# A change to a kernel

A Trainium2 kernel in raw Bass. Each change is traced through the code before it is run; then its result is given, and at the end why.

## The inputs

From the reference program:

~~~python
D_MODEL = 1024
BATCH = 1
SEQ = 1024
DEPTH = 1
CHUNK = 64
Q_BLOCK = 128
D_PLE = 256
D_MIX = D_MODEL
RET_WIDTH = D_MIX // 2
RET_HEADS = 4
RET_HEAD_DIM = RET_WIDTH // RET_HEADS
MLA_HEADS = 4
MLA_NOPE_DIM = 128
MLA_ROPE_DIM = 64
MLA_V_DIM = (D_MIX - RET_WIDTH) // MLA_HEADS
MLA_QK_DIM = MLA_NOPE_DIM + MLA_ROPE_DIM
Q_LORA = 256
KV_LORA = 128
D_FF = -(-8 * D_MODEL // (3 * 256)) * 256
ROPE_BASE = 10000.0
RMS_EPS = 1e-6
GN_EPS = 1e-5
IN_SIZES = (RET_WIDTH, RET_WIDTH, RET_WIDTH, RET_WIDTH, Q_LORA, KV_LORA, MLA_ROPE_DIM)
IN_COLS = sum(IN_SIZES)
IN_SPLITS = tuple(int(v) for v in np.cumsum(IN_SIZES)[:-1])
kernel_name = "hybrid_retention_mla_block"
_drawn_inputs = setup_inputs
def setup_inputs(seed: int = 0) -> dict:
    key = jax.random.key(seed)
    ks = jax.random.split(key, 20)
    f32 = jnp.float32
    def w(k, shape, fan_in):
        return jax.random.normal(k, shape, f32) * (fan_in ** -0.5)
    def gain(k, shape):
        return 1.0 + 0.02 * jax.random.normal(k, shape, f32)
    start = jax.random.randint(ks[2], (BATCH, 1), 0, 4096, dtype=jnp.int32)
    positions = (start + jnp.arange(SEQ, dtype=jnp.int32)[None, :]).astype(jnp.int32)
    return {
        "x": jax.random.normal(ks[0], (BATCH, SEQ, D_MODEL), f32),
        "p": jax.random.normal(ks[1], (DEPTH, BATCH, SEQ, D_PLE), f32),
        "positions": positions,
        "mix_norm_g": gain(ks[3], (DEPTH, D_MODEL)),
        "w_in": w(ks[4], (DEPTH, D_MODEL, IN_COLS), D_MODEL),
        "q_norm_g": gain(ks[5], (DEPTH, Q_LORA)),
        "w_uq": w(ks[6], (DEPTH, Q_LORA, MLA_HEADS * MLA_QK_DIM), Q_LORA),
        "kv_norm_g": gain(ks[7], (DEPTH, KV_LORA)),
        "w_ukv": w(ks[8], (DEPTH, KV_LORA, MLA_HEADS * (MLA_NOPE_DIM + MLA_V_DIM)), KV_LORA),
        "w_o": w(ks[9], (DEPTH, D_MIX, D_MODEL), D_MIX),
        "ffn_norm_g": gain(ks[10], (DEPTH, D_MODEL)),
        "w_ffn_gate": w(ks[11], (DEPTH, D_MODEL, D_FF), D_MODEL),
        "w_ffn_up": w(ks[12], (DEPTH, D_MODEL, D_FF), D_MODEL),
        "w_ffn_down": w(ks[13], (DEPTH, D_FF, D_MODEL), D_FF),
        "ple_norm_g": gain(ks[14], (DEPTH, D_MODEL)),
        "w_ple_gate": w(ks[15], (DEPTH, D_MODEL, D_MODEL), D_MODEL),
        "w_ple_proj": w(ks[16], (DEPTH, D_PLE, D_MODEL), D_PLE),
        "final_norm_g": gain(ks[17], (D_MODEL,)),
    }
def setup_inputs(seed=0):
    import zlib
    import numpy as np
    out = dict(_drawn_inputs(seed))
    spreads = {}
    factors = {'mix_norm_g': 3.549,
     'q_norm_g': 8.0,
     'kv_norm_g': 8.0,
     'ffn_norm_g': 4.538,
     'ple_norm_g': 8.0,
     'final_norm_g': 2.872}
    for name, (base, spread) in spreads.items():
        noise = np.random.default_rng([zlib.crc32(name.encode()), seed]).standard_normal(out[name].shape)
        drawn = base * np.exp(spread * noise) if base else spread * noise
        out[name] = __import__('jax').numpy.asarray(drawn.astype(out[name].dtype))
    for name, factor in factors.items():
        out[name] = (out[name] * factor).astype(out[name].dtype)
    return out
~~~

## The kernel

This version passes the check below. Parts that the changes do not touch are left out, as marked.

~~~python
from contextlib import ExitStack
import numpy as np
import concourse.bass as bass
from concourse import mybir
F32 = mybir.dt.float32
F32R = mybir.dt.float32r
I32 = mybir.dt.int32
U16 = mybir.dt.uint16
ALU = mybir.AluOpType
ACT = mybir.ActivationFunctionType
AXX = mybir.AxisListType.X
P = 128
S = 1024
D = 1024
T = S // P
K = D // P
CHUNK = 64
HEADS = 4
HD = 128
ROPE = 64
QL, KVL = 256, 128
MLA_IN = QL + KVL + ROPE
QK = HD + ROPE
FF = 2816
GROUP = 2
NG = FF // P // GROUP
PLE = 256
HALF = 512
EPS, GN_EPS = 1e-6, 1e-5
SCALE = float(QK) ** -0.5
MASKED = -3.0e38
TWO_PI = 2.0 * np.pi
PI_A = 6.28125
PI_B = float(np.float32(np.floor((TWO_PI - PI_A) * 2.0 ** 18) / 2.0 ** 18))
PI_C = float(TWO_PI - PI_A - PI_B)
ROUND = 1.5 * 2.0 ** 23
C_IDENT, C_INV, C_DEC = 0, P, P + 64
C_KDEC = C_DEC + HEADS * P
C_CDEC = C_KDEC + HEADS
C_END = C_CDEC + HEADS
def shape_tables():
    table = np.zeros((P, C_END), np.float32)
    table[:, C_IDENT:C_IDENT + P] = np.eye(P)
    half = HD // 2
    scaled = np.float32(-np.log(10000.0)) * np.arange(half, dtype=np.float32) / np.float32(half)
    table[:, C_INV:C_INV + half] = np.exp(scaled)
    log_g = np.log1p(-np.exp2(-5.0 - np.arange(HEADS)))
    i = np.arange(P)
    query_decay = np.zeros((P, HEADS * P), np.float32)
    for h in range(HEADS):
        seen = (i[:, None] // CHUNK) <= (i[None, :] // CHUNK)
        decay = np.exp(log_g[h] * np.abs(i[:, None] - i[None, :])) * seen * HD ** -0.5
        table[:, C_DEC + h * P:C_DEC + (h + 1) * P] = decay
        table[:, C_KDEC + h] = np.exp(log_g[h] * (P - 1.0 - i)) * HD ** -0.5
        table[:, C_CDEC + h] = np.exp(log_g[h] * P)
        query_decay[:, h * P:(h + 1) * P] = np.exp(log_g[h] * (i + 1.0))[None, :]
    return table, query_decay
def build(nc, t_in, out):
    ctx = ExitStack()
    with ctx:
        def sb(name, shape, dt=F32):
            return ctx.enter_context(nc.sbuf_tensor(name, shape, dt))
        def sem(name):
            return ctx.enter_context(nc.semaphore(name))
        X = sb("X", [P, T * D])
        HTH = sb("HTH", [P, K, S], F32R)
        HTL = sb("HTL", [P, K, S], F32R)
        WF = sb("WF", [P, 20480], F32R)
        RAW = sb("RAW", [P, 4096])
        TMP = sb("TMP", [P, 4096])
        TAB = sb("TAB", [P, 2, T, 64])
        CST = sb("CST", [P, C_END])
        GB = sb("GB", [P, D])
        GC = sb("GC", [P, QL + KVL])
        POS = sb("POS", [P, T], I32)
        POSF = sb("POSF", [P, T])
        NEGH = sb("NEGH", [P, 16])
        PIH = sb("PIH", [P, 1])
# ... lines 79 to 84 stand in the diff
        COS, SIN = TAB[:, 0], TAB[:, 1]
        JUNK = TAB[:, :, :, :].rearrange("p a t n -> p (a t n)")
        RET = X[:, 0:T * HALF].rearrange("p (t n) -> p t n", t=T)
        CKV = X[:, T * HALF:2 * T * HALF].rearrange("p (t n) -> p t n", t=T)
        VALL = CKV
        QDEC = GB[:, HALF:2 * HALF]
        def tmp(a, n):
            return TMP[:, a:a + n]
        def bank(b, n=HALF):
            return PS[:, b, 0:n]
        class Norm:
            def __init__(self, name, rows=True, turned=True, split=True):
                self.squares = sem(name + "_squares")
                self.rstd = sem(name + "_rstd")
                if rows:
                    self.normed = sem(name + "_normed")
                if turned:
                    self.turned = sem(name + "_turned")
                if split:
                    self.hi = sem(name + "_hi")
                    self.lo = sem(name + "_lo")
        n_mix, n_ple = Norm("mix", rows=False, turned=False), Norm("ple", rows=False)
        n_ffn, n_out = Norm("ffn", split=False), Norm("final", turned=False, split=False)
        s_att = sem("s_att")
        s_e = [sem(f"s_e{i}") for i in range(4)]
        s_ident, s_const, s_gain, s_gk = sem("s_ident"), sem("s_const"), sem("s_gain"), sem("s_gk")
        s_warm, w_even_hi, w_even_lo = sem("s_warm"), sem("w_even_hi"), sem("w_even_lo")
        s_x = [sem(f"s_x{i}") for i in range(4)]
        s_raw = [sem(f"s_raw{i}") for i in range(4)]
        s_rawb = [sem(f"s_rawb{i}") for i in range(4)]
        w_hi, w_lo = sem("w_hi"), sem("w_lo")
        s_setup, s_tab, s_sin = sem("s_setup"), sem("s_tab"), sem("s_sin")
        lat_done, ckv_out = sem("lat_done"), sem("ckv_out")
        lat_rstd, lat_rows, lat_rope = sem("lat_rstd"), sem("lat_rows"), sem("lat_rope")
        def big(slot, part, k, n=HALF):
            a = slot * 8192 + part * 4096 + k * HALF
            return WF[:, a:a + n]
        def raw(m):
            return RAW[:, (m % 4) * 1024:(m % 4) * 1024 + 1024]
        M_LAT, M_RET, M_WO1, M_FFN = 0, 4, 20, 24
        M_PLE = M_FFN + NG * 6
        def arrived(eng, m, more=0):
            eng.wait_ge(s_raw[m % 4], 16 * (m // 4 + 1) + more)
        def split_hi(e, m, dst, src, more=0):
            arrived(e, m, more * 4)
            nc.scalar.copy(dst, src).then_inc(w_hi, 1)
        def split_lo(e, m, dst, hi, src, more=0):
            e.wait_ge(w_hi, m + 1 + more)
            nc.vector.tensor_tensor(dst, src, hi.bitcast(F32), ALU.subtract).then_inc(w_lo, 1)
        def granule_hi(e, g, c, m):
            a = g * 8192 + c * 1024
            split_hi(e, m, WF[:, a:a + 1024], raw(m))
        def granule_lo(e, g, c, m):
            a = g * 8192 + c * 1024
            split_lo(e, m, WF[:, a + 4096:a + 5120], WF[:, a:a + 1024], raw(m))
        def gained_hi(dst, src, gain):
            return nc.scalar.activation(dst, src, ACT.Copy, scale=gain)
        def gained_lo(dst, src, hi, gain):
            return nc.vector.scalar_tensor_tensor(dst, src, gain, hi.bitcast(F32), ALU.mult, ALU.subtract)
        def mixed_hi(gains, g, c, src, n=HALF):
            for i in range(2):
                a = g * 8192 + c * 1024 + i * HALF
                last = gained_hi(WF[:, a:a + n], src[:, i * n:i * n + n], gains[:, 2 * c + i:2 * c + i + 1])
            last.then_inc(w_hi, 1)
        def mixed_lo(gains, g, c, src, n=HALF):
            for i in range(2):
                a = g * 8192 + c * 1024 + i * HALF
                last = gained_lo(WF[:, a + 4096:a + 4096 + n], src[:, i * n:i * n + n], WF[:, a:a + n],
                                 gains[:, 2 * c + i:2 * c + i + 1])
            last.then_inc(w_lo, 1)
        def product(dst, tile, slot, n=HALF, before=None):
            tok = slice(tile * P, tile * P + P)
            for k in range(K):
                if before:
                    before(k)
                w_h, w_l = big(slot, 0, k, n), big(slot, 1, k, n)
                nc.tensor.matmul(dst, HTH[:, k, tok], w_h, start=(k == 0), stop=False)
                nc.tensor.matmul(dst, HTH[:, k, tok], w_l, start=False, stop=False)
                last = nc.tensor.matmul(dst, HTL[:, k, tok], w_h, start=False, stop=(k == K - 1))
            return last
        def words_of(x):
            return x.bitcast(U16).rearrange("p (n b) -> p b n", b=2)
        def halves(x):
            return x.rearrange("p (b n) -> p b n", b=2)
        def blocks(x):
            return x.rearrange("p (c n) -> p c n", n=P)
# ... lines 171 to 209 left out
        def sp_1(e):
# ... lines 211 to 238 left out
            sp_head_weights(e, 0, 0)
            turned(5)
            sp_head_weights(e, 0, 1)
            rows(3)
            turned(6)
            sp_head_weights(e, 0, 2)
            sp_head_weights(e, 0, 3)
# ... lines 246 to 345 left out
            link(nc.vector.tensor_scalar(turns, ang, 1.0 / TWO_PI, ROUND, ALU.mult, ALU.add))
            link(nc.vector.tensor_scalar(turns, turns, ROUND, None, ALU.subtract))
            link(nc.vector.scalar_tensor_tensor(ang, turns, -PI_A, ang, ALU.mult, ALU.add))
        N_FIRST, N_TAB = 5, 9
        def tables_act(e):
            e.wait_ge(s_tab, N_TAB)
            turns = tmp(1536, 512).rearrange("p (t n) -> p t n", t=T)
            nc.scalar.activation(SIN, COS, ACT.Sin).then_inc(s_sin, 1)
            e.wait_ge(s_sin, 1)
            nc.scalar.activation(COS, turns, ACT.Sin, bias=PIH[:, 0:1], scale=-1.0).then_inc(s_sin, 1)
        def dve_1(e):
            def weights_lo(c):
                e.wait_ge(w_hi, M_RET + c + 1)
                mixed_lo(GK, 0, c, raw(c))
            def low(t, k=0, n=K):
                e.wait_ge(n_mix.hi, 2 * t + (k + n) // 4)
                d = slice(t * P, t * P + P)
                nc.vector.tensor_tensor(HTL[:, k:k + n, d], rows_turned(t)[:, k:k + n], HTH[:, k:k + n, d].bitcast(F32),
                                        ALU.subtract).then_inc(n_mix.lo, n // 4)
            def slices(c):
                for i in range(2):
                    a = 8192 + c * 1024 + i * HALF
                    e.wait_ge(w_hi if i else w_even_hi, c + 1)
                    gained_lo(WF[:, a + 4096:a + 4096 + MLA_IN], raw(c)[:, i * MLA_IN:(i + 1) * MLA_IN],
                              WF[:, a:a + MLA_IN], GK[:, 2 * c + i:2 * c + i + 1]).then_inc(w_lo if i else w_even_lo, 1)
            low(0, 0, 4)
            slices(0)
            low(0, 4, 4)
            slices(1)
            slices(2)
            slices(3)
            low(1)
            for t in range(T):
                if t + 2 < T:
                    low(t + 2)
                if t == 2:
                    e.wait_ge(s_const, 16 * 4)
                if t in (3, 4):
                    tables_dve(e, t == 3)
                if 3 <= t <= 6:
                    weights_lo(t - 3)
                if t >= 2:
                    latent_rows(e, t - 2)
            for t in range(T - 2, T):
                latent_rows(e, t)
        def latents_rope(e):
            e.wait_ge(lat_rows, 3 * T)
            z = CKV[:, :, QL + KVL:MLA_IN].rearrange("p t (h n) -> p t h n", h=2)
            a4, b4 = (X[:, c:c + 512].rearrange("p (t h n) -> p t h n", t=T, h=2) for c in (3072, 3584))
            for x, table in ((a4, COS), (b4, SIN)):
                w = table[:, :, 0:64:2].unsqueeze(2).to_broadcast([P, T, 2, 32])
                nc.vector.tensor_tensor(x, z, w, ALU.mult).then_inc(lat_rope, 1)
            e.wait_ge(lat_rope, 2)
            nc.vector.tensor_tensor(z[:, :, 0], a4[:, :, 0], b4[:, :, 1], ALU.subtract).then_inc(lat_rope, 1)
            nc.vector.tensor_tensor(z[:, :, 1], a4[:, :, 1], b4[:, :, 0], ALU.add).then_inc(lat_rope, 1)
            e.wait_ge(lat_rope, 4)
            nc.vector.tensor_copy(CKV[:, :, MLA_IN:HALF], CKV[:, :, QL + KVL:MLA_IN]).then_inc(lat_rope, 1)
        def latent_rows(e, t):
            b = PS[:, LAT_AT[t]]
            e.wait_ge(n_mix.rstd, 2 * t + 2)
            e.wait_ge(ckv_out, 2 * t + 2)
            nc.vector.tensor_scalar(CKV[:, t, QL + KVL:MLA_IN], b[:, QL + KVL:MLA_IN], rstd_of(0, t), None,
                                    ALU.mult).then_inc(lat_rows, 1)
            e.wait_ge(lat_rstd, 4 * t + 4)
            for n, (a, b_end) in enumerate(((0, QL), (QL, QL + KVL))):
                nc.vector.scalar_tensor_tensor(CKV[:, t, a:b_end], b[:, a:b_end], ST[:, 32 + 2 * t + n:33 + 2 * t + n],
                                               GC[:, a:b_end], ALU.mult, ALU.mult).then_inc(lat_rows, 1)
        def idle_products(n):
            for _ in range(n):
                nc.tensor.matmul(bank(7, P), IDLE, IDLE, start=True, stop=True)
        def pe_1(e):
            e.wait_ge(s_setup, 1)
            idle_products(18)
            def first(k):
                if k == 4:
                    e.wait_ge(n_mix.lo, 2)
                e.wait_ge(w_lo if k % 2 else w_even_lo, k // 2 + 1)
            for t in range(T):
                e.wait_ge(n_mix.lo, 2 * t + 2 if t else 1)
                product(bank(LAT_AT[t], MLA_IN), t, 1, MLA_IN, first if t == 0 else None).then_inc(lat_done, 1)
# ... lines 426 to 431 stand in the diff
            return u % T < T - 1
        def states_before(u):
            return u - u // T
        gn_stats, gn_rstd, gn_rows, r_done = (sem("gn_stats"), sem("gn_rstd"),
                                                       sem("gn_rows"), sem("r_done"))
        NR = HEADS * T
        def Z(u):
            return tmp((u % 4) * 512, 512)
        AB = tmp(2048, 512)
        PT2 = [tmp(2560, 128), tmp(2688, 128)]
        ON = [tmp(2816, 128), tmp(2944, 128)]
        QKT = [tmp(3072, 256), tmp(3328, 256)]
        QDT = [tmp(3584, 128), tmp(3712, 128)]
        STATE = tmp(3840, 128)
        KD = [GB[:, c * P:c * P + P] for c in range(4)]
        B_T, B_S, B_KV = 0, 1, 3
        B_O = (2, 6)
        def sp_head_weights(e, h, c):
            w = t_in["w_in"][:, 0:4 * HALF].rearrange("(k p) (s c) -> p k s c", p=P, s=4)
            e.wait_ge(w_lo, 4 * h + c + 1)
# ... lines 452 to 467 stand in the diff
                e.wait_ge(w_lo, m0 + c - 3)
                for k in range(2):
                    e.dma_start(raw(m0 + c)[:, k * HALF:(k + 1) * HALF],
                                w[:, 2 * c + k, half * HALF:(half + 1) * HALF]).then_inc((s_rawb if k else s_raw)[c], 16)
        def spare(t, n=2):
            return RET[:, t:t + n, 3 * P:HALF].bitcast(U16).rearrange("p c (b n) -> p c b n", b=2)
        def latent_blocks(i):
            return CKV[:, i // 2, (i % 2) * 256:(i % 2) * 256 + 256].bitcast(U16).rearrange("p (c n b) -> p c b n", c=2, b=2)
        def latents_split(e, i):
            if i == 0:
                e.wait_ge(lat_rope, 5)
                e.wait_ge(lat_rows, 3 * T)
            nc.gpsimd.tensor_copy(spare(4), latent_blocks(i)).then_inc(lat_words, 1)
        def sp_latents(e, i):
            e.wait_ge(lat_words, 2 * i + 1)
            if i:
                e.wait_ge(lat_words, 2 * i)
            for c in range(2):
                e.dma_start_transpose(spare(6 + c, 1)[:, 0], spare(4 + c, 1)[:, 0].rearrange("p b n -> p (b n)")).then_inc(
                    lat_turned[c], 16)
        def latents_join(e, i):
            for c in range(2):
                e.wait_ge(lat_turned[c], 16 * (i + 1))
            nc.gpsimd.tensor_copy(latent_blocks(i), spare(6)).then_inc(lat_words, 1)
        def latents_hi(e, t):
            if t == 0:
                e.wait_ge(z_proj, NR - T)
            e.wait_ge(lat_words, 4 * t + 4)
            nc.scalar.copy(CT[0][:, :, t * P:t * P + P],
                           CKV[:, t].rearrange("p (k n) -> p k n", k=4)).then_inc(lat_hi, 1)
        def latents_lo(e, t):
            e.wait_ge(lat_hi, t + 1)
            d = slice(t * P, t * P + P)
            nc.vector.tensor_tensor(CT[1][:, :, d], CKV[:, t].rearrange("p (k n) -> p k n", k=4),
                                    CT[0][:, :, d].bitcast(F32), ALU.subtract).then_inc(lat_lo, 1)
        QUERY_BANK, VALUE_BANK = (4, 7) * 4, (5, 0) * 4
        TURN_BANK = (1, 2, 3, 6, 1, 6, 4, 7)
        def latent_queries(e, t):
            free, count = ((z_out, 2 * NR - 2), (a_w_lo, 2))[t] if t < 2 else (b_ab, 2 * t - 2)
            if t == 0:
                e.wait_ge(b_w_lo, 2)
            e.wait_ge(lat_lo, t + 1)
            e.wait_ge(free, count)
            tok = slice(t * P, t * P + P)
# ... lines 512 to 518 stand in the diff
        def rotary_turn(e, t):
            free, count = ((r_probs, NR), (gn_rows, NR - 1), (r_state, states_before(NR)), (gn_rows, NR),
                           (b_qr, 1), (b_qr, 4), (b_ab, 14), (b_ab, 16))[t]
            e.wait_ge(b_qs, t + 1)
            e.wait_ge(free, count)
            for h in range(HEADS):
                last = nc.tensor.transpose(PS[:, TURN_BANK[t], h * P:h * P + P], QS[t % 2][:, h * P:h * P + P], ident)
            last.then_inc(b_turn, 1)
        def rotary_products(e, t):
            e.wait_ge(b_q, t + 1)
            if t >= 2:
                e.wait_ge(b_rot, 2 * t - 2)
            z = bank(QUERY_BANK[t], 256).rearrange("p (g n) -> p g n", g=2 * HEADS)
            for x, table in ((QA[t % 2], COS), (QB[t % 2], SIN)):
                w = table[:, t, 0:64:2].unsqueeze(1).to_broadcast([P, 2 * HEADS, 32])
                nc.vector.tensor_tensor(x.rearrange("p (g n) -> p g n", g=2 * HEADS), z, w,
                                        ALU.mult).then_inc(b_ab, 1)
        def rotary_sums(e, t):
            a, b, q = (x[t % 2].rearrange("p (h i n) -> p h i n", h=HEADS, i=2) for x in (QA, QB, QRF))
            e.wait_ge(b_ab, 2 * t + 2)
            if t >= 2:
                e.wait_ge(b_qs, t - 1)
            nc.gpsimd.tensor_tensor(q[:, :, 0], a[:, :, 0], b[:, :, 1], ALU.subtract).then_inc(b_rot, 1)
            nc.gpsimd.tensor_tensor(q[:, :, 1], a[:, :, 1], b[:, :, 0], ALU.add).then_inc(b_rot, 1)
        def rotary_high(e, t, engine):
            e.wait_ge(b_rot, 2 * t + 2)
            if t == 0:
                e.wait_ge(qd_out, NR)
            elif t == 1:
                e.wait_ge(r_probs, NR)
            else:
                e.wait_ge(b_turn, t - 1)
            high = QS[t % 2].rearrange("p (h n) -> p h n", h=HEADS)[:, :, 0:64].bitcast(F32R)
            engine(high, QRF[t % 2].rearrange("p (h n) -> p h n", h=HEADS)).then_inc(b_qh, 1)
        def rotary_low(e, t):
            e.wait_ge(b_qh, t + 1)
            qs = QS[t % 2].rearrange("p (h n) -> p h n", h=HEADS)
            nc.vector.tensor_tensor(qs[:, :, 64:128], QRF[t % 2].rearrange("p (h n) -> p h n", h=HEADS), qs[:, :, 0:64],
                                    ALU.subtract).then_inc(b_qs, 1)
        def value_rows(e, t):
            e.wait_ge(b_v, t + 1)
            nc.scalar.copy(VALL[:, t], bank(VALUE_BANK[t])).then_inc(b_v_out, 1)
        def rotary_rows(e, t):
            e.wait_ge(b_turn, t + 1)
            nc.scalar.copy(QRA[:, :, t * P:t * P + P],
                           bank(TURN_BANK[t]).rearrange("p (h n) -> p h n", h=HEADS)).then_inc(b_qr, 1)
        def pe_2(e):
            e.wait_ge(s_ident, 16)
            for s in range(NR + 3):
                if s < 5:
                    e.wait_ge(lat_rows, 3 * (1, 3, 4, 6, 7)[s])
                if s < NR:
                    if s % T == 0:
                        e.wait_ge(w_lo, M_RET + 4 * (s // T + 1))
                    if s >= 2:
                        e.wait_ge(z_out, 2 * (s - 1))
                    def amid(k):
                        if k == 4:
                            query_weights(e, W_QK_AT.index(s - NR + T))
                    product(bank(4 + s % 2), s % T, s // T % 2,
                            before=amid if s - NR + T in W_QK_AT else None).then_inc(z_proj, 1)
                elif s == NR:
# ... lines 581 to 595 stand in the diff
                                     start=True, stop=True).then_inc(r_scores, 1)
                if s > NR:
                    latent_queries(e, s - NR + 1)
                    latent_values(e, s - NR + 1)
                u = s - 3
                if 0 <= u < NR:
                    e.wait_ge(r_probs, u + 1)
                    e.wait_ge(qd_out, u + 1)
                    e.wait_ge(rot, 3 * u + 3)
                    if u:
                        e.wait_ge(r_state, states_before(u))
                    if u >= 2:
                        e.wait_ge(gn_rows, u - 1)
                    V = Z(u)[:, 2 * P:3 * P]
                    last = nc.tensor.matmul(bank(B_O[u % 2], P), PT2[u % 2], V, start=True, stop=(u % T == 0))
                    if u % T:
                        last = nc.tensor.matmul(bank(B_O[u % 2], P), QDT[u % 2], STATE, start=False, stop=True)
                    if carried(u):
                        last = nc.tensor.matmul(bank(B_KV, P), KD[u % 4], V, start=True, stop=True)
                    last.then_inc(r_okv, 1)
                if s == NR:
                    latent_queries(e, 1)
                    latent_values(e, 1)
            rotary_turn(e, 0)
        def act_2(e):
            for s in range(NR + 1):
                if s - NR + T in W_QK_AT:
                    query_weights_hi(e, W_QK_AT.index(s - NR + T))
                if s < NR:
                    e.wait_ge(z_proj, s + 1)
                    if s >= 4:
                        e.wait_ge(r_done, s - 3)
                        e.wait_ge(r_okv, s - 3)
                    b = PS[:, 4 + s % 2]
                    r = rstd_of(0, s % T)
                    nc.scalar.activation(Z(s)[:, 0:3 * P], b[:, 0:3 * P], ACT.Copy, scale=r).then_inc(z_out, 1)
                    nc.scalar.activation(Z(s)[:, 3 * P:4 * P], b[:, 3 * P:4 * P], ACT.Silu, scale=r).then_inc(z_out, 1)
# ... lines 633 to 643 stand in the diff
                    if head:
                        e.wait_ge(z_proj, head * T)
                    arrived(e, M_RET + 4 + 4 * head + c)
                    e.wait_ge(s_rawb[c], 16 * (head + 2))
                    mixed_hi(GK, (head + 1) % 2, c, raw(c))
                if NR - T <= s < NR:
                    latents_hi(e, s - NR + T)
                    latent_weights_hi(e, s - NR + T)
            value_rows(e, 1)
        def pool_2(e):
            e.wait_ge(s_const, 16 * 4)
            for s in range(NR + 3):
                if s < NR:
                    z = Z(s)[:, 0:2 * P].rearrange("p (q h n) -> p q h n", q=2, h=2)
                    ab = AB.rearrange("p (x q h n) -> p x q h n", x=2, q=2, h=2)
                    e.wait_ge(rot_ab, 2 * s + 2)
                    nc.gpsimd.tensor_tensor(z[:, :, 0], ab[:, 0, :, 0], ab[:, 1, :, 1], ALU.subtract).then_inc(rot, 1)
# ... lines 661 to 666 stand in the diff
                    if carried(s):
                        nc.gpsimd.tensor_tensor(KD[s % 4], Z(s)[:, P:2 * P], dec.to_broadcast([P, P]),
                                                ALU.mult).then_inc(rot, 1)
                u = s - 3
                if 0 <= u < NR:
                    e.wait_ge(gn_stats, 2 * u + 2)
                    var, r = ST[:, 65:66], ST[:, 66:67]
                    nc.gpsimd.tensor_tensor(r, var, GNE[:, 0:1], ALU.add).then_inc(gn_rstd, 1)
                    e.wait_ge(gn_rstd, 2 * u + 1)
                    nc.gpsimd.tensor_tensor(r, r, NEGH[:, 0:1], ALU.pow).then_inc(gn_rstd, 1)
                    if s >= NR - 1:
                        rotary_sums(e, s - NR + 1)
                    e.wait_ge(gn_rows, u + 1)
                    head = u // T
                    nc.gpsimd.tensor_tensor(RET[:, u % T, head * HD:(head + 1) * HD], ON[u % 2],
                                            Z(u)[:, 3 * P:4 * P], ALU.mult).then_inc(r_done, 1)
                if 4 <= s < 4 + 2 * T:
# ... lines 684 to 689 stand in the diff
            for s in range(NR + 3):
                if s - NR + T in W_QK_AT:
                    query_weights_lo(e, W_QK_AT.index(s - NR + T))
                if s < NR:
                    z = Z(s)[:, 0:2 * P].rearrange("p (g n) -> p g n", g=4)
                    ab = AB.rearrange("p (x g n) -> p x g n", x=2, g=4)
                    e.wait_ge(z_out, 2 * s + 2)
                    if s:
                        e.wait_ge(rot, 3 * s - 1)
                    for x, table in enumerate((COS, SIN)):
                        w = table[:, s % T].unsqueeze(1).to_broadcast([P, 4, 64])
# ... lines 701 to 709 stand in the diff
                    nc.vector.tensor_tensor(QDT[u % 2], QKT[u % 2][:, 0:P], QDEC[:, head * P:head * P + P],
                                            ALU.mult).then_inc(qd_out, 1)
                u = s - 2
                if 0 <= u < NR:
                    e.wait_ge(r_scores, u + 1)
                    if u >= 2:
                        e.wait_ge(r_okv, u - 1)
                    col = C_DEC + u // T * P
                    nc.vector.tensor_tensor(PT2[u % 2], bank(B_S, P), CST[:, col:col + P], ALU.mult).then_inc(r_probs, 1)
                if NR - T <= s < NR:
                    latents_lo(e, s - NR + T)
                if s > NR:
                    rotary_low(e, s - NR - 1)
                u = s - 3
                if 0 <= u < NR:
                    e.wait_ge(r_okv, u + 1)
                    nc.vector.bn_stats(ST[:, 68:74], bank(B_O[u % 2], P)).then_inc(gn_stats, 1)
                    if u:
                        e.wait_ge(r_state, states_before(u))
                    e.wait_ge(gn_stats, 2 * u + 1)
                    if u % T and carried(u):
                        cross = CST[:, C_CDEC + u // T:C_CDEC + u // T + 1]
                        nc.vector.scalar_tensor_tensor(STATE, STATE, cross, bank(B_KV, P),
                                                       ALU.mult, ALU.add).then_inc(r_state, 1)
                    elif carried(u):
                        nc.vector.tensor_copy(STATE, bank(B_KV, P)).then_inc(r_state, 1)
                    nc.vector.bn_aggr(ST[:, 64:66], ST[:, 68:74]).then_inc(gn_stats, 1)
                    if s >= NR - 1:
                        rotary_products(e, s - NR + 1)
                    e.wait_ge(gn_rstd, 2 * u + 2)
                    if u >= 2:
                        e.wait_ge(r_done, u - 1)
                    nc.vector.tensor_scalar(ON[u % 2], bank(B_O[u % 2], P), ST[:, 64:65], ST[:, 66:67],
                                            ALU.subtract, ALU.mult).then_inc(gn_rows, 1)
                if s < NR - T and s % 2 == 0:
                    head, c = s // T, s % T // 2
                    if head:
                        e.wait_ge(z_proj, head * T)
                    e.wait_ge(w_hi, M_RET + 4 + 4 * head + c + 1)
                    mixed_lo(GK, (head + 1) % 2, c, raw(c))
                if NR - T <= s < NR:
                    latent_weights_lo(e, s - NR + T)
        lat_words = sem("lat_words")
        lat_turned = [sem("lat_turned0"), sem("lat_turned1")]
        lat_hi, lat_lo = sem("lat_hi"), sem("lat_lo")
        b_w, b_w_lo, b_v, b_v_out = sem("b_w"), sem("b_w_lo"), sem("b_v"), sem("b_v_out")
        b_q, b_ab, b_rot, b_qs, b_turn, b_qr = (sem("b_q"), sem("b_ab"), sem("b_rot"), sem("b_qs"),
                                                sem("b_turn"), sem("b_qr"))
        q_w, a_w, a_w_lo = sem("q_w"), sem("a_w"), sem("a_w_lo")
        b_qh, o_w_hi, o_w_lo = sem("b_qh"), sem("o_w_hi"), sem("o_w_lo")
        a_proj, a_hi, a_lo = sem("a_proj"), sem("a_hi"), sem("a_lo")
        a_scores, a_max, a_bias = sem("a_scores"), sem("a_max"), sem("a_bias")
        a_exp, a_prob, a_turn = sem("a_exp"), sem("a_prob"), sem("a_turn")
        a_pt, a_pv, a_o_hi, a_o_lo = sem("a_pt"), sem("a_pv"), sem("a_o_hi"), sem("a_o_lo")
        a_vh = sem("a_vh")
        a_turn_left, a_pt_left = sem("a_turn_left"), sem("a_pt_left")
        rt_turned, rt_hi, rt_lo = sem("rt_turned"), sem("rt_hi"), sem("rt_lo")
        CT = [WF[:, 0:4096].rearrange("p (k n) -> p k n", k=4), WF[:, 4096:8192].rearrange("p (k n) -> p k n", k=4)]
        WS = 16384
        WQ = [WF[:, WS + p * 1024:WS + p * 1024 + 1024].rearrange("p (h k n) -> p h k n", h=HEADS, k=2) for p in range(2)]
        WR = [WF[:, WS + 2048 + p * 1024:WS + 2560 + p * 1024].rearrange("p (k n) -> p k n", k=2) for p in range(2)]
        WV = [WF[:, WS + 2560 + p * 1024:WS + 3072 + p * 1024] for p in range(2)]
        QRA = HTH[:, 0:4]
        QT = [[HTL[:, 0], HTL[:, 1]], [HTL[:, 2], HTL[:, 3]]]
        KT = [CT[0][:, 2], CT[1][:, 2]]
        KR = [CT[0][:, 3], CT[1][:, 3]]
        QA, QB, QRF = ([RAW[:, a:a + 256], RAW[:, a + 256:a + 512]] for a in (2560, 3072, 3584))
        QS = [QDEC, CST[:, C_DEC:C_DEC + HALF]]
        PT = [tmp(2048, 1024), tmp(3072, 1024)]
        VH = GB[:, :].rearrange("p (t n) -> p t n", t=T)
        RAWU = RAW[:, 0:1024].rearrange("p (h k n) -> p h k n", h=HEADS, k=2)
        RAWK = RAW[:, 1024:1536].rearrange("p (h n) -> p h n", h=HEADS)
        RAWR = RAW[:, 1536:2048].rearrange("p (k n) -> p k n", k=2)
        RAWV = RAW[:, 2048:2560]
        RAWO = RAW[:, 2560:3584]
        def three(dst, pairs):
            for i, (a, b) in enumerate(pairs):
                for n, (x, y) in enumerate(((0, 0), (0, 1), (1, 0))):
                    last = nc.tensor.matmul(dst, a[x], b[y], start=(i + n == 0), stop=(i == len(pairs) - 1 and n == 2))
            return last
# ... lines 790 to 867 left out
        def pe_3a(e):
# ... lines 869 to 876 left out
            e.wait_ge(b_v_out, T - 1)
# ... lines 878 to 909 left out
        def pe_scores(e, n):
# ... lines 911 to 913 left out
            if n == 2:
                e.wait_ge(b_v_out, T)
# ... lines 916 to 1088 left out
        def pool_3b(e):
            e.wait_ge(b_v_out, T)
# ... lines 1091 to 1794 left out
        def ring_hi(e, u):
# ... lines 1796 to 1807 left out
            done, count = rows_arrived(u)
            e.wait_ge(done, count)
# ... lines 1810 to 2274 left out
~~~

## The check

Each version is built for the chip and then run in the instruction-level simulator with its race detector on. The run must end, and the outputs must be finite and agree with the reference within bounds. A version can fail by a data race, a semaphore race, a deadlock, NaN or inf, wrong values, a read of memory that it has not written, or a refusal by the build. The simulator fills memory that was never written with NaN and refuses most reads of bytes that still belong to an earlier tile.

## Change 1, to the kernel above

~~~diff
--- before.py
+++ after.py
@@ -79,6 +79,7 @@
         GNE = sb("GNE", [P, 1])
         ST = sb("ST", [P, 128])
         GK = sb("GK", [P, 3 * K])
+        QKW = sb("QKW", [P, 2 * P])
         PS = ctx.enter_context(nc.psum_tensor("PS", [P, 8, HALF], F32))
         ident = CST[:, C_IDENT:C_IDENT + P]
         X3 = X[:, :].rearrange("p (t n) -> p t n", t=T)
@@ -426,6 +427,7 @@
         z_proj, z_out = sem("z_proj"), sem("z_out")
         rot_ab, rot = sem("rot_ab"), sem("rot")
         qk_turned, qk_out, qd_out = sem("qk_turned"), sem("qk_out"), sem("qd_out")
+        qk_words, qk_dma = sem("qk_words"), sem("qk_dma")
         r_scores, r_probs, r_okv = sem("r_scores"), sem("r_probs"), sem("r_okv")
         r_state = sem("r_state")
         def carried(u):
@@ -452,16 +454,37 @@
             for k in range(2):
                 e.dma_start(RAW[:, c * 1024 + k * HALF:c * 1024 + (k + 1) * HALF].rearrange("p (s c) -> p s c", s=4),
                             w[:, 2 * c + k, :, h * HD:(h + 1) * HD]).then_inc((s_rawb if k else s_raw)[c], 16)
+        N_DMA = NR - T
+        QK_HALVES = QKW[:, :].bitcast(U16)
+        def qk_halves_t(u):
+            return Z(u)[:, 0:2 * P].bitcast(U16)
+        def qk_split(e, u):
+            e.wait_ge(rot, 3 * u + 2)
+            nc.gpsimd.tensor_copy(halves(QK_HALVES), words_of(Z(u)[:, 0:2 * P])).then_inc(qk_words, 1)
+        def sp_qk(e, u):
+            e.wait_ge(qk_words, 2 * u + 1)
+            e.wait_ge(rot, 3 * u + 3)
+            e.dma_start_transpose(blocks(qk_halves_t(u)), QK_HALVES).then_inc(qk_dma, 16)
+        def qk_join(e, u):
+            e.wait_ge(qk_dma, 16 * (u + 1))
+            if u >= 2:
+                e.wait_ge(r_scores, u - 1)
+                e.wait_ge(qd_out, u - 1)
+            nc.gpsimd.tensor_copy(words_of(QKT[u % 2]), halves(qk_halves_t(u))).then_inc(qk_words, 1)
+        def qk_ready(e, u):
+            if u < N_DMA:
+                e.wait_ge(qk_words, 2 * u + 2)
+            else:
+                e.wait_ge(qk_out, u - N_DMA + 1)
         def sp_retention(e):
             for c in range(4):
                 sp_head_weights(e, 1, c)
-            sp_head_weights(e, 2, 0)
-            sp_head_weights(e, 2, 1)
-            for i in range(2 * T):
-                sp_latents(e, i)
-                n = (i + 3) // 2
-                if i % 2 and n < 8:
-                    sp_head_weights(e, 2 + n // 4, n % 4)
+            for u in range(N_DMA):
+                sp_qk(e, u)
+                if 3 <= u < 3 + 2 * T:
+                    sp_latents(e, u - 3)
+                if u % 2 == 0 and u < 2 * T:
+                    sp_head_weights(e, 2 + u // T, u % T // 2)
         def sp_out_weights(e, half, m0, which):
             w = t_in["w_o"].rearrange("(k p) n -> p k n", p=P)
             for c in which:
@@ -512,7 +535,7 @@
             three(bank(QUERY_BANK[t], 256), [([CT[x][:, k, tok] for x in range(2)], [WR[y][:, k] for y in range(2)])
                                              for k in range(2)]).then_inc(b_q, 1)
         def latent_values(e, t):
-            free, count = ((z_out, 2 * NR), (qk_out, NR))[t] if t < 2 else (b_v_out, t - 1)
+            free, count = ((z_out, 2 * NR), (qk_out, NR - N_DMA))[t] if t < 2 else (b_v_out, t - 1)
             e.wait_ge(free, count)
             tok = slice(t * P, t * P + P)
             three(bank(VALUE_BANK[t]), [([CT[x][:, 2, tok] for x in range(2)], WV)]).then_inc(b_v, 1)
@@ -581,15 +604,15 @@
                     latent_queries(e, 0)
                     latent_values(e, 0)
                 u = s - 1
-                if 0 <= u < NR:
+                if N_DMA <= u < NR:
                     e.wait_ge(rot, 3 * u + 2)
-                    if u:
-                        e.wait_ge(qk_out, u)
+                    if u > N_DMA:
+                        e.wait_ge(qk_out, u - N_DMA)
                     nc.tensor.transpose(PS[:, B_T, 0:P], Z(u)[:, 0:P], ident)
                     nc.tensor.transpose(PS[:, B_T, P:2 * P], Z(u)[:, P:2 * P], ident).then_inc(qk_turned, 1)
                 u = s - 2
                 if 0 <= u < NR:
-                    e.wait_ge(qk_out, u + 1)
+                    qk_ready(e, u)
                     if u:
                         e.wait_ge(r_probs, u)
                     nc.tensor.matmul(bank(B_S, P), QKT[u % 2][:, P:2 * P], QKT[u % 2][:, 0:P],
@@ -633,11 +656,11 @@
                 else:
                     value_rows(e, 0)
                 u = s - 1
-                if 0 <= u < NR:
-                    e.wait_ge(qk_turned, u + 1)
-                    if u >= 2:
-                        e.wait_ge(r_scores, u - 1)
-                        e.wait_ge(qd_out, u - 1)
+                if N_DMA <= u < NR:
+                    e.wait_ge(qk_turned, u - N_DMA + 1)
+                    e.wait_ge(r_scores, u - 1)
+                    e.wait_ge(qd_out, u - 1)
+                    e.wait_ge(qk_words, 2 * N_DMA)
                     nc.scalar.copy(QKT[u % 2], bank(B_T, 2 * P)).then_inc(qk_out, 1)
                 if s < NR - T and s % 2 == 0:
                     head, c = s // T, s % T // 2
@@ -661,6 +684,10 @@
                     nc.gpsimd.tensor_tensor(z[:, :, 1], ab[:, 0, :, 1], ab[:, 1, :, 0],
                                             ALU.add).then_inc(rot, 1 if carried(s) else 2)
                     e.wait_ge(rot, 3 * s + 2)
+                    if 1 <= s <= N_DMA:
+                        qk_join(e, s - 1)
+                    if s < N_DMA:
+                        qk_split(e, s)
                     if s >= 4:
                         e.wait_ge(r_okv, s - 3)
                     dec = CST[:, C_KDEC + s // T:C_KDEC + s // T + 1]
@@ -684,6 +711,8 @@
                     latents_join(e, s - 4)
                 if 3 <= s < 3 + 2 * T:
                     latents_split(e, s - 3)
+        def decayed_at(s):
+            return [u for u in (s - 2, s - 1) if 0 <= u < NR and (u < N_DMA) == (u == s - 2)]
         def dve_2(e):
             e.wait_ge(s_sin, 2)
             e.wait_ge(s_const, 16 * 5)
@@ -701,9 +730,8 @@
                         nc.vector.tensor_tensor(ab[:, x], z, w, ALU.mult).then_inc(rot_ab, 1)
                 if s == 2:
                     latents_rope(e)
-                u = s - 1
-                if 0 <= u < NR:
-                    e.wait_ge(qk_out, u + 1)
+                for u in decayed_at(s):
+                    qk_ready(e, u)
                     if u >= 2:
                         e.wait_ge(r_okv, u - 1)
                     head = u // T
~~~

### Trace

1. Inventory, hunk by hunk.
 - `QKW` is a new SBUF buffer, [128, 256] F32, 1024 bytes per partition.
 - `qk_words` and `qk_dma` are two new semaphores.
 - `N_DMA = NR - T` = 24. The helpers `qk_split`, `sp_qk`, `qk_join` and `qk_ready` are new, and `sp_retention` is reordered.
 - `latent_values` waits `qk_out` for 8 instead of 32.
 - PE transposes into bank 0 only for u = 24..31; scores use `qk_ready`.
 - The ACT copy into `QKT` runs only for u = 24..31 and also waits `qk_words` 48.
 - Pool gains a join and a split per step.
 - DVE's `QDT` product follows `decayed_at`.

2. Space. X, HTH and HTL take 98304 bytes; WF 81920; RAW and TMP 32768; TAB 4096; CST 712*4 = 2848; GB 4096; GC 1536; POS and POSF 64; NEGH 64; PIH and GNE 8; ST 512; GK 96. The total is 226312, and 227336 with `QKW`. The Trainium skill gives 224 KiB = 229376 active, with about 208 KiB usable after the descriptor scratch. The passing kernel already exceeds 208 KiB, so that scratch is not subtracted in full here, and at most 2040 bytes remain. Padding each small buffer to 32 bytes costs under 100 bytes. The left-out lines could hold another buffer, which cannot be settled here.

3. Is the data layout right? `words_of(Z(u)[:, 0:2 * P])` is [128, 2, 256], low words then high words. `halves(QK_HALVES)` is [128, 2, 256] over 512 uint16, so the shapes agree. Blocks 0..3 of `QKW` are q low, k low, q high, k high. `blocks(...)` is [128, 4, 128], each block transposed. `halves(qk_halves_t(u))` then pairs blocks 0, 1 as low and 2, 3 as high, and `words_of(QKT[u % 2])` interleaves them. Columns 0:128 become q transposed and 128:256 k transposed, which is what the PE transposes produced. 16-bit integers survive an fp32 copy exactly. Layout holds.

4. Is the transpose legal? It is a 2-byte dtype issued from SP, with an SBUF destination and 128 partitions. `Z(u)` starts at multiples of 2048 bytes inside TMP. The base of `QKW` follows small buffers, so its 32-byte alignment depends on allocator padding that is not printed; the destination rests on TMP alone. `sp_latents` already uses the same form with two blocks. Both kinds of transpose leave from SP, a single stream, so the two-stream corruption does not arise among the printed lines.

5. Can the DMA overwrite `Z(u)` while it is being read? Readers of columns 0:256 are DVE's AB products, the split and the KD product. The AB products precede the rotation through `rot_ab`. The split is covered by `e.wait_ge(qk_words, 2 * u + 1)`, and KD by `e.wait_ge(rot, 3 * u + 3)`. At u = 7 nothing is carried, and the add increments `rot` by 2 to 24 = 3*7+3, so the wait is met after the add. The V and gate columns, 256:512, are untouched.

6. Counts of `qk_words`. Pool order is split 0 (1), join 0 (2), split 1 (3), ..., split 23 (47), join 23 (48, at s = 24). `qk_ready(u)` waits 2u+2, exactly join u. All increments come from Pool, so no other engine can fill a count.

7. Reuse of `QKW`: could split s overwrite it while transpose s-1 still reads? Join s-1 precedes it on Pool and waits `16 * (u + 1)`, the full count. That also keeps one QK transpose in flight, so `qk_dma` cannot be filled by a later transfer.

8. Reuse of `QKT`. Join u waits `r_scores` u-1 and `qd_out` u-1, meaning the readers of tile u-2 are done. At u = 24 ACT writes `QKT[0]` after `r_scores` 23 and `qd_out` 23, which cover tile 22, and `qk_words` 48. For later u, scores u-2 and decay u-2 are again covered.

9. Reuse of `Z` at ACT step s: it waits `r_done` and `r_okv` s-3. The second implies scores s-4, which waited for join s-4, the last reader of the transposed halves. The chain closes.

10. PE tail. At s = 25, u = 24 transposes without a `qk_out` wait; bank 0's printed earlier users are latents, released through `lat_rows`. At u = 25 it waits `qk_out` 1, the copy of u = 24. `latent_values(1)` at 8 means all eight copies. Whether left-out code waits on the old `qk_out` or `qk_turned` totals cannot be seen.

11. `decayed_at`: s = 2 gives [0]; s = 24 gives [22]; s = 25 gives [23, 24]; s = 26 gives [25]; s = 32 gives [31]. Every u appears once and in order, so `qd_out` counts hold. For u >= 2, `r_okv` u-1 guards `QDT` reuse. At s = 25, u = 24 needs `r_okv` 23, i.e. tile 22, which PE issues at its own s = 25. That in turn needs `r_probs` 23 from DVE s = 24, and `qd_out` 23 likewise.
 - Before it at PE s = 25 stand transpose 24 and scores 23; the latter needs join 23 from Pool s = 24 and `r_probs` 23. No DVE s = 25 result beyond the AB products is needed. No cycle.

12. Deadlock through SP. At u = 0, `sp_qk(0)` needs split 0 and KD 0, then head weights (2, 0) wait `w_lo` 9, DVE's end of s = 0. At even u the wait is for DVE's end of s = u, for example u = 8 waits 13. `sp_qk(u+1)` is needed by Pool only at s = u+2.
 - Does DVE s = u need Pool s = u+2? It needs `qk_words` 2(u-2)+2, from Pool s = u-1, and `gn_rstd` from Pool s = u. No.
 - ACT's `mixed_hi` at s = 8 needs head 2's granule 0, issued at u = 0; at s = 16 it needs head 3's, issued at u = 8.

13. Latents. `sp_latents(i)` follows `sp_qk(i + 3)` and waits `lat_words` 2i+1, set at the end of Pool s = i+3. Pool s = i+4 first joins QK u = i+3, issued earlier, then `latents_join(i)`. The last is i = 15 at u = 18, joined at s = 19, before head 3 uses the RET columns and before `latents_hi` at s = 24.

14. Later SP loads now follow `sp_qk(23)`, which needs only Pool s = 23; nothing there waits for s = 24. The guards of those loads are partly left out.

15. Weighing. No printed line leaves an access unordered or a count short. The riskiest access is the in-place transpose into `Z(u)`, closed by the `qk_words` 2u+1 and `rot` 3u+3 waits. The remaining doubt is the space, at most 2040 bytes, the base of `QKW`, and unseen users of `qk_out`. The forecast is a pass.

Verdict before the run: it passes the check (chance of passing: 80 in 100).

### Result

The version passed the check. It also gave the right result on a Trainium2 chip.

## Why change 1 passed

A near version deadlocked:

~~~text
DeadlockException: Deadlock detected!
simulate(): machine quiescent with 14 timeline(s) still parked — deadlock:
  Core 0: PE is stuck at I-8264 (Matmult, kernel.py:816): qk_out (Sem155) is 8 and must be >= 32. Everything found on this core that adds to it has run; ACT I-2532 (TensorCopy, kernel.py:664) is the last in program order.
  Core 0: PL is stuck at I-1410 (TensorTensor, kernel.py:701): gn_stats (Sem163) is 60 and must be >= 62. DVE I-4894 (BNStats, kernel.py:754) would add 1, but comes 3 instructions after I-4889, where DVE is stuck; 3 more instructions would add to it.
[cut]
~~~

From that version to this one:

~~~diff
--- before.py
+++ after.py
@@ -536,5 +536,5 @@
                                              for k in range(2)]).then_inc(b_q, 1)
         def latent_values(e, t):
-            free, count = ((z_out, 2 * NR), (qk_out, NR))[t] if t < 2 else (b_v_out, t - 1)
+            free, count = ((z_out, 2 * NR), (qk_out, NR - N_DMA))[t] if t < 2 else (b_v_out, t - 1)
             e.wait_ge(free, count)
             tok = slice(t * P, t * P + P)
~~~

The easiest place to break was the release of bank 0 for `latent_values(1)`. `B_T` is 0 and `VALUE_BANK` puts tile 1 in bank 0, so the matmul must follow the last ACT copy out of it. The change confines PE transposes and `nc.scalar.copy(QKT[u % 2], bank(B_T, 2 * P)).then_inc(qk_out, 1)` to `N_DMA <= u < NR`, that is u = 24..31. `qk_out` therefore ends at 8. The line `(qk_out, NR - N_DMA)` asks for exactly 8, so it is met by the last copy and still orders the bank.

The near version kept `(qk_out, NR)`. Its message ties directly: PE stuck, `qk_out` "is 8 and must be >= 32", with ACT I-2532 the last increment in program order. PE stops at its s = 32, after tile 29. Pool waits for `gn_stats` 62, which is tile 30; DVE is parked three instructions ahead of the BNStats, likely on tile 31's scores, which PE issues at s = 33.

The deciding rule comes from the code and the message: a wait must not ask for more than all increments supply. In the kernel before the change all 32 tiles were copied by ACT, which made 32 reachable.

Elsewhere `qk_ready` splits the counts the same way: `2 * u + 2` on `qk_words`, `u - N_DMA + 1` on `qk_out`.

The trace in hindsight. Step 10 decided it: "`latent_values(1)` at 8 means all eight copies", which recounts as 32 - 24 = 8. Step 11 then showed tiles 23 and 24 both decayed at s = 25 without a cycle.



Step 10 also rested on unprinted lines: `LAT_AT` is not shown, so bank 0's earlier latent users were assumed. Steps 2, 4 and 14 left open unseen buffers, the base of `QKW`, and the guards of later loads. The build, the run and the chip result show that space sufficed, that the transpose gave right data, and that no left-out wait needs the old total of 32.

To carry over. When part of a loop's tiles moves to another engine, recount the total of each semaphore the old path incremented and compare every remaining wait on it, including waits outside that loop that use it to release a PSUM bank.
